# A change to a kernel

A Trainium2 kernel in raw Bass for eight cores. Each change is traced through the code before it is run; then its result is given, and at the end why.

## The inputs

From the reference program:

~~~python
D_MODEL = 1024
BATCH = 1
SEQ = 1024
DEPTH = 1
CHUNK = 64
N_META = 16
N_HEADS = 8
HEAD_DIM = 64
V_HEAD_DIM = 2 * HEAD_DIM
QK_COLS = N_HEADS * 2 * HEAD_DIM
ATTN_WIDTH = N_HEADS * V_HEAD_DIM
ROPE_DIMS = HEAD_DIM // 4
ROPE_THETA = 500000.0
Q_BLOCK = 128
NEG_INF = -1e30
CONV_WIDTH = D_MODEL
CONV_K = 31
SPLIT_IDX = [QK_COLS, 2 * QK_COLS, 2 * QK_COLS + ATTN_WIDTH,
             2 * QK_COLS + ATTN_WIDTH + 2 * CONV_WIDTH]
IN_COLS = 2 * QK_COLS + ATTN_WIDTH + 2 * CONV_WIDTH + 2 * D_MODEL
PEER_HEADS = 8
PEER_KEYS = 128
PEER_N = PEER_KEYS * PEER_KEYS
PEER_DKEY = 256
PEER_TOPK = 16
PEER_TOKEN_BLOCK = 128
LN_EPS = 1e-5
DEEPNORM_ALPHA = (2 * DEPTH) ** 0.25
DEEPNORM_BETA = (8 * DEPTH) ** -0.25
kernel_name = "hybrid_diffattn_conformer_peer_block"
~~~

The reference program's inputs, by name, type and shape, before any split over the cores:

~~~text
x: float32 [1, 1024, 1024]
meta: float32 [16, 1024]
ln_in_g: float32 [1024]
ln_in_b: float32 [1024]
w_in: float32 [1, 1024, 7168]
b_in: float32 [1, 7168]
lambda_q1: float32 [1, 64]
lambda_k1: float32 [1, 64]
lambda_q2: float32 [1, 64]
lambda_k2: float32 [1, 64]
subln_g: float32 [1, 128]
w_attn_proj: float32 [1, 1024, 1024]
dw_kernel: float32 [1, 31, 1024]
dw_bias: float32 [1, 1024]
conv_ln_g: float32 [1, 1024]
conv_ln_b: float32 [1, 1024]
w_conv_proj: float32 [1, 1024, 1024]
b_conv_proj: float32 [1, 1024]
w_out: float32 [1, 1024, 1024]
b_out: float32 [1, 1024]
ln1_g: float32 [1, 1024]
ln1_b: float32 [1, 1024]
peer_wq: float32 [1, 1024, 2048]
peer_subkeys: float32 [1, 8, 2, 128, 128]
peer_u: float32 [1, 16384, 1024]
peer_v: float32 [1, 16384, 1024]
ln2_g: float32 [1, 1024]
ln2_b: float32 [1, 1024]
~~~

## The kernel

This version passes the check below. Parts that the changes do not touch are left out, as marked.

~~~python
import math
import concourse.bass as bass
from concourse import mybir
F32 = mybir.dt.float32
F32R = mybir.dt.float32r
U32 = mybir.dt.uint32
ACT = mybir.ActivationFunctionType
ALU = mybir.AluOpType
AX = mybir.AxisListType
CORES = 8
P = 128
D = 1024
KD = D // P
# ... lines 14 to 20 left out
TAPS = 31
PAD = TAPS - 1
K = 16
KEYS = 128
HALF = 4
TILES = T // P + 1
BANK = 512
# ... lines 28 to 33 left out
OWN = PAD
META = PAD + T
COLS = PAD + L
C_QKV = 0
C_GLU = C_QKV + 12
C_QKV2 = C_GLU + 16
C_FILL = C_QKV2 + 12
FILL_GROUPS = [("gate", 0), ("gate", 1), ("conv", 0), ("gate", 2), ("conv", 1), ("gate", 3)]
C_ATTN = C_FILL + 4 * len(FILL_GROUPS)
C_OUT = C_ATTN + 8
C_QUERY = C_OUT + 8
C_U = C_QUERY + 16
C_V = C_U + 128
CHUNKS = C_V + 128
UGROUPS = 32
SEARCH = 2
PICKS = 33
BATCH = 4
# ... lines 52 to 58 stand in the diff
HIGHS = [(4, 5, 6, 7, 8, 9)] * 2 + [(4, 5, 6, 7, 8)] * 2
LOWS = [(10, 11, 12, 13, 14, 15)] * 2 + [(10, 11, 12, 13, 14)] * 2
SLOTS = 22
class Ring:
    def __init__(self):
        self.raw, self.hi, self.lo, self.landed, self.made = [], [], [], [], []
        self.raw_before, self.parts_before = [], []
        last, loads = {}, {}
        for i in range(CHUNKS):
            use = len([x for x in RUNS if x <= i]) - 1
            raws, his, los = RAWS[use], HIGHS[use], LOWS[use]
            first = RUNS[use] if use != 1 else 0
            split = i - first - len([x for x in WHOLE if first <= x < i])
            r, h, l = raws[(i - RUNS[use]) % len(raws)], his[split % len(his)], los[split % len(los)]
            self.raw.append(r), self.hi.append(h), self.lo.append(l)
            self.made.append(len([x for x in range(i + 1) if x not in WHOLE]))
            self.raw_before.append(last.get(r, (C_V - 1, False) if r in (16, 17) else None))
            self.parts_before.append(last.get(h))
            last[r] = (i, i not in WHOLE)
            if i not in WHOLE:
                last[h], last[l] = (i, False), (i, False)
            loads[r] = loads.get(r, 0) + 1
            self.landed.append(16 * loads[r])
class Chain:
    def __init__(self, eng, sem):
        self.eng, self.sem, self.n = eng, sem, 0
    def mark(self, ins):
        ins.then_inc(self.sem, 1)
        self.n += 1
        return self.n
    def then(self, ins):
        self.eng.wait_ge(self.sem, self.mark(ins))
# ... lines 91 to 96 left out
def encoder_block(nc, A, out):
    def sem(name):
        return nc.alloc_semaphore(name=name)
    base = 16512
    def place(name, shape, at, dt=F32):
        return nc.alloc_sbuf_tensor_at(name, shape, dt, offset=base + at)
    KB = 1024
    identity = place("identity", [P, P], 0)
    X = 512 + 64 * KB
    TAIL = X + 128 * KB
    HT = COLS * KD * 4
    KT = X + 2 * HT
    VA = KT + HALF * L * 4
    hT = place("hT", [P, 2, KD, COLS], X, F32R)
    hT_hi, hT_lo = hT[:, 0, :, :], hT[:, 1, :, :]
    kT = place("kT", [P, HALF, L], KT)
# ... lines 113 to 115 left out
    UP = W + 4 * KB
    u_pad = place("u_pad", [P, KD, PAD + P], UP)
    YC = UP + KD * (PAD + P) * 4
    y_conv = place("y_conv", [P, KD, P], YC)
    MK = YC + 4 * KB
    kmask = place("kmask", [P, L], MK, F32R)
    PR = MK + L * 4
    prob = place("prob", [P, 2, L], PR)
    slot_at = [512 + 4 * KB * j for j in range(16)] + [TAIL + 4 * KB, TAIL + 8 * KB, VA, VA + 4 * KB, VA + 14 * KB, PR + 4 * KB]
    raw_slot = [place(f"raw{j}", [P, D], x) for j, x in enumerate(slot_at)]
    part_slot = [place(f"part{j}", [P, D], x, F32R) for j, x in enumerate(slot_at)]
    ring = Ring()
# ... lines 128 to 130 left out
    qT = place("qT", [P, HALF, P], QT)
    o_all = place("o_all", [P, HEADS, P], QT + 2 * KB)
    SM = QT + 6 * KB + 64
    xin = place("xin", [P, 2, D], VA)
    xn = place("xn", [P, 2, D], VA + 8 * KB)
    ln_g = place("ln_g", [P, D], UP)
    ln_b = place("ln_b", [P, D], UP + 4 * KB)
    k_tok = place("k_tok", [P, 2, BANK], PR)
# ... lines 139 to 145 stand in the diff
    def beside(name, r):
        return place(name, [P, BANK], (X + r * COLS * 4 + 640 + 31) // 32 * 32)
    tg = [beside(f"tg{g}", KD + g) for g in range(4)]
    cd = [beside(f"cd{f}", KD + 4 + f) for f in range(2)]
    v_bias = [beside(f"v_bias{f}", KD + 6 + f) for f in range(2)]
    zT_hi, zT_lo = (x[:, :, 704:704 + P] for x in (hT_hi, hT_lo))
# ... lines 152 to 155 left out
    z = place("z", [P, KD, P], YC)
    o_sq = place("o_sq", [P, 2, HALF, P], YC)
# ... lines 158 to 168 left out
    h1T_hi = place("h1T_hi", [P, KD, P], TAIL + 4 * KB, F32R)
    h1T_lo = place("h1T_lo", [P, KD, P], TAIL + 8 * KB, F32R)
    hot1 = place("hot1", [P, 2, BATCH, KEYS], slot_at[9])
    hot2 = place("hot2", [P, 2, BATCH, KEYS], slot_at[15])
    c_hi = place("c_hi", [P, 2, 4, P], slot_at[9], F32R)
    c_lo = place("c_lo", [P, 2, 4, P], slot_at[15], F32R)
    picks = place("picks", [P, 3, P], TAIL + 12 * KB)
    h1T = place("h1T", [P, KD, P], X + 44 * KB)
# ... lines 177 to 207 left out
    taps = small("taps", [P, KD, TAPS])
    hmask = small("hmask", [P, PAD])
# ... lines 210 to 214 left out
    chan = small("chan", [P, 5, KD])
# ... lines 216 to 227 left out
    PS = nc.alloc_psum_tensor("ps", [P, 8, BANK], F32)
    raw_in = [sem(f"raw_in{j}") for j in range(SLOTS)]
    hi_made, lo_made, used = sem("hi_made"), sem("lo_made"), sem("used")
    first_in, rope_in, mask_in, param_in = sem("first_in"), sem("rope_in"), sem("mask_in"), sem("param_in")
    qkb_in, vb_in = sem("qkb_in"), sem("vb_in")
    x_first = [sem("x_first0"), sem("x_first1")]
    x_in = [sem("x_in0"), sem("x_in1")]
    x_used, ln_var, ln_std, ln_xn = sem("x_used"), sem("ln_var"), sem("ln_std"), sem("ln_xn")
# ... lines 236 to 242 stand in the diff
    at_tr, at_wt, at_o, at_oev = (sem("at_" + x) for x in ("tr", "wt", "o", "oev"))
    y_tr, y_ev, y_var, y_std, y_hat = (sem("y_" + x) for x in ("tr", "ev", "var", "std", "hat"))
    z_tr, z_s, z_hi, z_lo = (sem("z_" + x) for x in ("tr", "s", "hi", "lo"))
    tgb_in, cdb_in, ga_ev, ga_th = (sem(x) for x in ("tgb_in", "cdb_in", "ga_ev", "ga_th"))
    o_small, o_var, o_std, o_norm = (sem("o_" + x) for x in ("small", "var", "std", "norm"))
    o_biased = sem("o_biased")
    o_tr, o_hi, o_lo = (sem("o_" + x) for x in ("tr", "hi", "lo"))
    m_done, m_tr, m_hi, m_lo, m_late = (sem("m_" + x) for x in ("done", "tr", "hi", "lo", "late"))
    o_late = sem("o_late")
    ln1_in, r_var, r_std, h1_done = (sem(x) for x in ("ln1_in", "r_var", "r_std", "h1_done"))
    h_tr, h_hi, h_lo, h_all = (sem("h_" + x) for x in ("tr", "hi", "lo", "all"))
    sub_in = sem("sub_in")
    qy_ev, qy_tr, qy_tev, qy_s, qy_sev = (sem("qy_" + x) for x in ("ev", "tr", "tev", "s", "sev"))
    cv_found, cv_exp, picked, p_tr, p_ev = (sem(x) for x in ("cv_found", "cv_exp", "picked", "p_tr", "p_ev"))
    ge, g_mm, g_ev = (sem(x) for x in ("ge", "g_mm", "g_ev"))
    hot_dve, hot_act, hot_bare = (sem(x) for x in ("hot_dve", "hot_act", "hot_bare"))
    vt, cf_done, ch, cl = sem("vt"), sem("cf_done"), sem("ch"), sem("cl")
    ln2_in, f_first, f_var, f_std = (sem(x) for x in ("ln2_in", "f_first", "f_var", "f_std"))
    f_done, f_out = sem("f_done"), sem("f_out")
    ATTN_ORDER = (2, 3, 0, 1, 6, 7, 4, 5)
    OUT_ORDER = (0, 1, 4, 5, 2, 3, 6, 7)
    def chunk_source(i):
        if C_ATTN <= i < C_OUT:
            return A["weights"][C_ATTN + ATTN_ORDER[i - C_ATTN]]
        if C_OUT <= i < C_QUERY:
            return A["weights"][C_OUT + OUT_ORDER[i - C_OUT]]
        if i < C_U:
            return A["weights"][i]
        return A["u"][i - C_U] if i < C_V else A["v"][i - C_V]
    def hi(i):
        return part_slot[ring.hi[i]][:, :]
    def lo(i):
        return part_slot[ring.lo[i]][:, :]
    def raw(i):
        return raw_slot[ring.raw[i]][:, :]
    five = PS[:, 0:5, :].rearrange("p b c -> p (b c)")
    S = [five[:, 0:L], five[:, 5 * BANK - L:5 * BANK]]
    REST = L - 2 * BANK
    KEY_RUNS = [[(0, BANK), (BANK, BANK), (2 * BANK, REST)], [(REST, BANK), (REST + BANK, BANK), (0, REST)]]
    W_AT = [(5, j * P) for j in range(4)] + [(6, P + j * P) for j in range(3)] + [(5, 0), (5, P)]
    W_RUNS = [(0, 4), (4, 3), (7, 2)]
    AHEAD = (2, 2)
# ... lines 285 to 290 stand in the diff
    def ln_cols(j):
        if j < TILES - 1:
            return [(0, P, OWN + j * P)]
        return [(0, PAD, 0), (PAD, M, META)]
    def ln_bank(f):
# ... lines 296 to 304 left out
    def qkv_first(half):
        return C_QKV2 if half else C_QKV
    def qkv_done(eng, half, u):
        first = qkv_first(half)
        if u == 0:
            eng.wait_ge(used, first + 4)
        elif u == TILES:
            eng.wait_ge(used, first + 8)
        elif u == 2 * TILES:
            eng.wait_ge(used, first + 12)
# ... lines 315 to 318 left out
    with nc.Block() as block:
        @block.sync
        def _(sp):
            sp.dma_start(xin[:, 0, :], A["x"][0]).then_inc(x_first[0], 16)
            for dst, src in ((ln_g[:, :], row(A["ln_in_g"])), (ln_b[:, :], row(A["ln_in_b"])),
                             (identity[:, :], A["identity"])):
                sp.dma_start(dst, src).then_inc(first_in, 16)
            for i in range(CHUNKS):
                if i == C_ATTN:
                    sp.wait_ge(at_o, HEADS)
                if ring.raw_before[i] is not None:
                    before, was_raw = ring.raw_before[i]
                    sp.wait_ge(lo_made if was_raw else used, ring.made[before] if was_raw else before + 1)
                sp.dma_start(raw(i), chunk_source(i)).then_inc(raw_in[ring.raw[i]], 16)
# ... lines 333 to 343 left out
        def _(pool):
            for dst, src in ((cos_t[:, :, :], A["rope_cos"]), (sin_t[:, :, :], A["rope_sin"])):
                pool.dma_start(dst, src).then_inc(rope_in, 16)
            for j in range(2, TILES):
# ... lines 348 to 350 left out
                else:
                    pool.dma_start(xin[0:PAD + M, j % 2, :], A["halo_meta"]).then_inc(x_in[j % 2], 16)
                if j == 2:
                    pool.dma_start(qk_bias[:, :], row(A["qk_bias"][0])).then_inc(qkb_in, 16)
            for dst, src in ((mask_raw[:, :], A["kmask"]), (qsel_raw[:, :], A["qsel"])):
                pool.dma_start(dst, src).then_inc(mask_in, 16)
            for dst, src in ((chan[:, :, :], A["chan"]), (taps[:, :, :], A["taps"]), (hmask[:, :], A["hmask"]),
# ... lines 358 to 360 left out
                pool.dma_start(dst, src).then_inc(param_in, 16)
            pool.wait_ge(at_o, HALF)
            pool.dma_start(qk_bias[:, :], row(A["qk_bias"][1])).then_inc(qkb_in, 16)
            pool.wait_ge(used, C_FILL)
# ... lines 365 to 368 left out
            for dst, name, count in ((cd, "b_conv_proj", cdb_in), (v_bias, "v_bias", vb_in), (out_bias, "b_out", ln1_in),
                                     (ln1_g, "ln1_g", ln1_in), (ln1_b, "ln1_b", ln1_in)):
                bias_rows(dst, name, range(2), count)
            pool.wait_ge(used, C_OUT + 6)
            pool.dma_start(sub[:, :, :], A["subkeys"]).then_inc(sub_in, 16)
        @block.tensor
        def _(pe):
            def three(dst, w_hi, w_lo, x_hi, x_lo, first, last):
                nc.tensor.matmul(dst, w_hi, x_hi, start=first, stop=False)
                nc.tensor.matmul(dst, w_hi, x_lo, start=False, stop=False)
                return nc.tensor.matmul(dst, w_lo, x_hi, start=False, stop=last)
            def project(dst, x_hi, x_lo, first_chunk, quarters=range(4), halves=None):
                for q in quarters:
# ... lines 382 to 384 left out
                    pe.wait_ge(lo_made, ring.made[c])
                    for e in range(2):
                        k = 2 * q + e
                        w = slice(e * BANK, e * BANK + BANK)
                        ins = three(dst, x_hi[:, k, :], x_lo[:, k, :], hi(c)[:, w], lo(c)[:, w], k == 0, k == KD - 1)
                    ins.then_inc(used, 1)
            def whole(dst, xs, c, first, last):
                pe.wait_ge(raw_in[ring.raw[c]], ring.landed[c])
                for e in range(2):
                    ins = nc.tensor.matmul(dst, xs[e], raw(c)[:, e * BANK:e * BANK + BANK], start=first and e == 0,
                                           stop=last and e == 1)
                ins.then_inc(used, 1)
# ... lines 397 to 408 left out
            def turn_ln(j):
# ... lines 410 to 413 left out
                    pe.wait_ge(ln_lo, 2 * j)
                for f in range(2):
                    for k in range(4):
                        ins = nc.tensor.transpose(PS[:, ln_bank(f), k * P:k * P + n],
                                                  src[0:n, (4 * f + k) * P:(4 * f + k + 1) * P], identity[0:n, 0:n])
# ... lines 419 to 437 stand in the diff
                g, q = divmod(x, 4)
                conv = FILL_GROUPS[g][0] == "conv"
                if g == len(FILL_GROUPS) - 1:
                    pe.wait_ge(at_ex, 4 * HALF)
                elif g and q == 0:
# ... lines 443 to 447 left out
            def qkv_unit(half, u):
# ... lines 449 to 451 left out
                first = qkv_first(half) + (0 if u == 0 else 4 if u <= TILES else 8)
# ... lines 453 to 457 left out
                for q in range(4):
                    c = first + q
                    pe.wait_ge(lo_made, ring.made[c])
                    for e in range(2):
                        k = 2 * q + e
                        w = slice(e * BANK, e * BANK + BANK)
                        ins = three(PS[0:n, bank, :], hT_hi[:, k, c0:c0 + n], hT_lo[:, k, c0:c0 + n],
                                    hi(c)[:, w], lo(c)[:, w], k == 0, k == KD - 1)
                    if one:
                        ins.then_inc(used, 1)
                if not one:
                    ins.then_inc(pj, 1)
            def turn_qk(half, u):
# ... lines 471 to 474 left out
                for h in range(HALF):
# ... lines 476 to 478 left out
            def scores(half, h):
                g = half * HALF + h
                if h:
                    pe.wait_ge(at_ex, 2 * g - 1)
                for m in range(2):
                    r = slice(m * HD, m * HD + HD)
# ... lines 485 to 492 left out
            def turn_weights(half, h, runs):
                g = half * HALF + h
# ... lines 495 to 508 left out
            def sum_values(half, h):
                g = half * HALF + h
# ... lines 511 to 520 left out
            for half in range(2):
                if half == 0:
                    pe.wait_ge(ln_lo, 2)
                else:
                    pe.wait_ge(at_ex, 2 * HALF)
                    pe.wait_ge(at_wt, 3 * HALF)
                for u in range(2 * TILES + 1):
                    if half == 0 and 1 <= u <= TILES:
                        if u < TILES:
                            turn_ln(u)
                        pe.wait_ge(ln_lo, 2 * u)
                    qkv_unit(half, u)
# ... lines 533 to 539 stand in the diff
                pe.wait_ge(v_ev, (half + 1) * TILES)
                pe.wait_ge(tk_ev, (half + 1) * 10)
                if half == 0:
                    pe.wait_ge(ln_lo, 2 * TILES)
                    pe.wait_ge(mask_made, 2)
                scores(half, 0)
# ... lines 546 to 549 left out
                fill = branch_piece if half else glu_piece
                ahead = AHEAD[half]
                for x in range(ahead):
                    fill(x)
                for h in range(HALF):
                    if h + 1 < HALF:
# ... lines 556 to 559 left out
                    fill(4 * h + ahead)
                    turn_weights(half, h, [2])
                    fill(4 * h + ahead + 1)
                    sum_values(half, h)
                    if h + 1 < HALF:
                        fill(4 * h + ahead + 2)
                        fill(4 * h + ahead + 3)
            for x in range(4 * HALF + AHEAD[1] - 2, 4 * len(FILL_GROUPS)):
                branch_piece(x)
            pe.wait_ge(at_oev, HEADS)
            for f in range(2):
# ... lines 571 to 573 left out
                for k in range(HALF):
                    ins = nc.tensor.transpose(PS[:, 6 + f, k * P:k * P + P], o_all[:, f * HALF + k, :], identity[:, :])
                ins.then_inc(o_tr, 1)
            def early(dst, x_hi, x_lo, first_chunk, first, last):
                for e in range(2):
                    c = first_chunk + e
                    pe.wait_ge(lo_made, ring.made[c])
                    for y in range(2):
                        k, w = 2 * e + y, slice(y * BANK, y * BANK + BANK)
                        ins = three(dst, x_hi[:, k, :], x_lo[:, k, :], hi(c)[:, w], lo(c)[:, w], first and k == 0,
                                    last and k == 3)
                    ins.then_inc(used, 1)
            def late(dst, x, first_chunk, first, last):
# ... lines 587 to 672 left out
            def second(i, f):
                b, j = divmod(i, 4)
                c = C_V + i
                pe.wait_ge(lo_made, ring.made[c])
# ... lines 677 to 679 left out
            for b in range(KEYS // 4):
# ... lines 681 to 683 left out
                for i in range(4 * b, 4 * b + 4):
                    if i < KEYS - 2:
                        second(i, 0)
                        second(i, 1).then_inc(used, 1)
            second(KEYS - 2, 0)
            second(KEYS - 1, 0).then_inc(f_first, 1)
            for i in (KEYS - 2, KEYS - 1):
                second(i, 1).then_inc(used, 1)
        @block.scalar
        def _(act):
            made = 0
            def high(upto):
                nonlocal made
                for i in range(made, min(upto, CHUNKS)):
                    if i in WHOLE:
                        continue
                    act.wait_ge(raw_in[ring.raw[i]], ring.landed[i])
                    if ring.parts_before[i] is not None:
                        act.wait_ge(used, ring.parts_before[i][0] + 1)
                    nc.scalar.activation(hi(i), raw(i), ACT.Copy).then_inc(hi_made, 1)
                made = max(made, min(upto, CHUNKS))
            c = Chain(act, act_chain)
            def ln_moments(j):
# ... lines 707 to 711 left out
                nc.scalar.activation(mv[0:n, u, 0:1], total, ACT.Copy, scale=1.0 / D)
                c.then(nc.scalar.activation(shift, total, ACT.Copy, scale=-1.0 / D))
                c.then(nc.scalar.activation(xn[0:n, u, :], xin[0:n, u, :], ACT.Square, bias=shift, accum_out=square))
                nc.scalar.activation(std[0:n, u, 1:2], square, ACT.Sqrt, bias=eps[0:n, :],
                                     scale=1.0 / D).then_inc(ln_std, 1)
# ... lines 717 to 720 left out
            def high_ln(j):
                for f in range(2):
                    act.wait_ge(ln_tr, 2 * j + f + 1)
                    for r0, n, c0 in ln_cols(j):
                        ins = nc.scalar.activation(hT_hi[:, 4 * f:4 * f + 4, c0:c0 + n],
                                                   half_tiles(ln_bank(f), f)[:, :, r0:r0 + n], ACT.Copy)
                    ins.then_inc(ln_hi, 1)
            def high_turned(dst, banks, turned, count, scale=1.0, halves=range(2)):
                for f in halves:
                    act.wait_ge(turned, f + 1)
# ... lines 731 to 739 stand in the diff
                for x in range(taken, min(upto, 2 * TAPS)):
                    if fused(x):
                        continue
                    k, q = divmod(x, 2)
                    if k >= 2:
                        act.wait_ge(conv_done, 2 * (k - 2) + q + 1)
                    for y in range(4):
                        j = 4 * q + y
                        src = u_pad[:, j, k:k + P]
                        if k == 0:
                            ins = nc.scalar.activation(y_conv[:, j, :], src, ACT.Identity, bias=chan[:, 2, j:j + 1],
                                                       scale=taps[:, j, 0:1])
                        else:
                            ins = nc.scalar.activation(prod[q][:, y, :], src, ACT.Copy, scale=taps[:, j, k:k + 1])
# ... lines 754 to 756 left out
            high(1)
            high_ln(0)
            high(2)
            root(1)
            high(4)
            act.wait_ge(eps_set, 1)
            ln_moments(2)
            def qk_copy(half, u):
# ... lines 765 to 767 left out
                if u == 0:
                    nc.scalar.activation(qT[:, :, :], src, ACT.Copy, scale=HD ** -0.5).then_inc(tk_ev, 1)
# ... lines 770 to 776 left out
            def exp_map(half, h, m):
                g = half * HALF + h
# ... lines 779 to 785 left out
                nc.scalar.activation(prob[:, m, :], S[m], ACT.Exp, bias=negmax[:, m:m + 1],
# ... lines 787 to 799 left out
            def gate_out(x):
                kind, g = FILL_GROUPS[x]
                if kind == "gate":
                    act.wait_ge(ga_ev, x + 1)
                    nc.scalar.activation(tg[g][:, :], tg[g][:, :], ACT.Tanh, scale=0.5).then_inc(ga_th, 1)
            def squares(f):
                act.wait_ge(o_biased, f + 1)
                nc.scalar.activation(o_sq[:, 1, :, :], o_all[:, f * HALF:f * HALF + HALF, :], ACT.Square,
                                     scale=2.0 ** -70).then_inc(o_small, 1)
            for half in range(2):
                first = qkv_first(half)
                fill = C_FILL if half else C_GLU
                if half:
                    act.wait_ge(u_masked, 1)
                high(first + 6)
                for u in range(2 * TILES + 1):
                    if half == 0 and 1 <= u < TILES:
                        high_ln(u)
                        if u + 2 < TILES:
                            ln_moments(u + 2)
                    if u == 0:
                        high(first + 10)
                    if u == TILES:
                        high(first + 12)
                    if u == TILES + 3:
                        high(fill + 2)
# ... lines 826 to 847 left out
                high(fill + 4)
                exp_map(half, 0, 0)
                exp_map(half, 0, 1)
                if half:
                    for f in range(2):
                        act.wait_ge(z_tr, f + 1)
                        for k in range(4 * f, 4 * f + 4):
                            ins = nc.scalar.activation(z[:, k, :], PS[:, 5 + f, (k % 4) * P:(k % 4 + 1) * P], ACT.Silu,
                                                       bias=chan[:, 4, k:k + 1], scale=chan[:, 3, k:k + 1])
                        ins.then_inc(z_s, 1)
                for h in range(HALF):
                    g = half * HALF + h
                    if half == 0:
                        glu_out(2 * h)
                    high(fill + 4 * h + AHEAD[half] + 6)
                    act.wait_ge(at_o, g)
                    weights_copy(g, range(2))
                    if h + 1 < HALF:
                        exp_map(half, h + 1, 0)
                    weights_copy(g, [2])
                    if h + 1 < HALF:
                        exp_map(half, h + 1, 1)
                    high(fill + 4 * h + AHEAD[half] + 8)
                    if half == 0:
                        glu_out(2 * h + 1)
                    elif h == 0:
                        act.wait_ge(used, C_FILL)
                        for f in range(2):
                            act.wait_ge(z_s, f + 1)
                            nc.scalar.activation(zT_hi[:, 4 * f:4 * f + 4, :], z[:, 4 * f:4 * f + 4, :],
                                                 ACT.Copy).then_inc(z_hi, 1)
                    elif h == 1:
                        squares(0)
# ... lines 881 to 883 left out
                    nc.scalar.activation(o_all[:, g, :], PS[:, 6, 0:P], ACT.Copy, scale=rr[:, g % 2, 0:1]).then_inc(at_oev, 1)
            high(C_FILL + 22)
            squares(1)
            high(C_ATTN)
            act.wait_ge(o_var, 1)
            nc.scalar.activation(o_ms[:, 1, :], o_ms[:, 1, :], ACT.Sqrt).then_inc(o_std, 1)
            high(C_ATTN + 2)
            high(C_ATTN + 3)
            high_turned(oT_hi, (6, 7), o_tr, o_hi, sub_g[:, 1:2], [0])
            act.wait_ge(o_tr, 2)
            nc.scalar.activation(oT_late[:, :, :], half_tiles(7, 1), ACT.Copy, scale=sub_g[:, 1:2]).then_inc(o_late, 1)
            high(C_ATTN + 4)
            gate_out(len(FILL_GROUPS) - 1)
            high(C_OUT + 1)
            high_turned(mT_hi, (2, 3), m_tr, m_hi, 0.5, [0])
            high(C_OUT + 4)
            act.wait_ge(m_tr, 2)
            nc.scalar.activation(mT_late[:, :, :], half_tiles(3, 1), ACT.Copy, scale=0.5).then_inc(m_late, 1)
            high(C_QUERY + 2)
# ... lines 903 to 905 left out
            def query_copy(g):
                act.wait_ge(used, C_QUERY + 4 * g + 4)
# ... lines 908 to 918 left out
            for g in range(4):
                high(C_QUERY + 4 * g + 8)
# ... lines 921 to 929 left out
            def scale_hots(b):
                act.wait_ge(hot_bare, batch_count(b))
                for x in range(BATCH):
                    y = BATCH * b + x
                    ins = nc.scalar.activation(hot2[:, b % 2, x, :], hot2[:, b % 2, x, :], ACT.Copy,
                                               scale=picks[:, 2, y:y + 1])
# ... lines 936 to 941 left out
            def high_coef(b):
                act.wait_ge(cf_done, b + 1)
                if b >= 2:
                    act.wait_ge(used, C_V + 4 * (b - 1))
                nc.scalar.activation(c_hi[:, b % 2, :, :], gate_tab[:, 4 * b:4 * b + 4, :], ACT.Copy).then_inc(ch, 1)
            for i in range(C_V - C_U):
                n, q = divmod(i, 4)
                high(C_U + i + 5)
                if q == 3:
                    act.wait_ge(used, C_U + i + 1)
# ... lines 952 to 978 left out
        def _(dve):
            c = Chain(dve, chain)
            made = 0
            def low(upto):
                nonlocal made
                for i in range(made, min(upto, CHUNKS)):
                    if i in WHOLE:
                        continue
                    dve.wait_ge(hi_made, ring.made[i])
                    nc.vector.tensor_tensor(lo(i), raw(i), hi(i).bitcast(F32),
                                            ALU.subtract).then_inc(lo_made, 1)
                made = max(made, min(upto, CHUNKS))
# ... lines 991 to 994 left out
            def variance(n, u, count):
                c.then(nc.vector.bn_aggr(mv[0:n, u, :], stats[0:n, :, :].rearrange("p a b -> p (a b)")))
                nc.vector.tensor_scalar(std[0:n, u, 0:1], mv[0:n, u, 1:2], LN_EPS, None, ALU.add).then_inc(count, 1)
            def norm(j):
                n, u = LN_ROWS[j], j % 2
                dst = h_own[:, :] if j == 0 else xn[0:n, u, :]
# ... lines 1001 to 1007 left out
                nc.vector.scalar_tensor_tensor(dst, xin[0:n, u, :], mv[0:n, u, 0:1], ln_g[0:n, :], ALU.subtract,
                                               ALU.mult).then_inc(x_used, 1)
# ... lines 1010 to 1012 left out
                nc.vector.scalar_tensor_tensor(dst, dst, std[0:n, u, 1:2], ln_b[0:n, :], ALU.mult,
                                               ALU.add).then_inc(ln_xn, 1)
            def low_ln(j):
                for f in range(2):
                    dve.wait_ge(ln_hi, 2 * j + f + 1)
                    for r0, n, c0 in ln_cols(j):
                        ins = nc.vector.tensor_tensor(hT_lo[:, 4 * f:4 * f + 4, c0:c0 + n],
                                                      half_tiles(ln_bank(f), f)[:, :, r0:r0 + n],
                                                      hT_hi[:, 4 * f:4 * f + 4, c0:c0 + n].bitcast(F32), ALU.subtract)
                    ins.then_inc(ln_lo, 1)
            def low_turned(dst, high_part, banks, high_made, count, scale, halves=range(2)):
                for f in halves:
                    k = slice(4 * f, 4 * f + 4)
                    dve.wait_ge(high_made, f + 1)
# ... lines 1027 to 1048 stand in the diff
            def add_taps(upto):
                nonlocal taken
                for x in range(taken, min(upto, 2 * TAPS)):
                    k, q = divmod(x, 2)
                    if k >= 2:
                        dve.wait_ge(conv_done, 2 * (k - 2) + q + 1)
                    if fused(x):
                        for j in range(4 * q, 4 * q + 4):
                            ins = nc.vector.scalar_tensor_tensor(y_conv[:, j, :], u_pad[:, j, k:k + P],
                                                                 taps[:, j, k:k + 1], y_conv[:, j, :], ALU.mult,
                                                                 ALU.add)
                    else:
                        dve.wait_ge(tap_done, len([z for z in range(x + 1) if not fused(z)]))
                        y = y_conv[:, 4 * q:4 * q + 4, :]
                        ins = nc.vector.tensor_tensor(y, y, prod[q][:, :, :], ALU.add)
# ... lines 1064 to 1067 left out
            low(1)
            low_ln(0)
            low(2)
            norm(1)
            low(4)
            def qk_out(half, u):
# ... lines 1074 to 1079 left out
                bias = qk_bias[0:n, (0 if u == 0 else BANK):(BANK if u == 0 else D)]
                x = k_tok[0:n, u % 2, :]
                nc.vector.tensor_tensor(x, PS[0:n, u % 4, :], bias, ALU.add).then_inc(qk_ev, 1)
# ... lines 1083 to 1087 left out
                for j, (a, b) in enumerate(((r1, cs), (r2, sn), (r2, cs), (r1, sn))):
                    ins = nc.vector.tensor_tensor(rot[0:n, j, :, :], a, b, ALU.mult)
                c.then(ins)
                nc.vector.tensor_tensor(r1, rot[0:n, 0, :, :], rot[0:n, 1, :, :], ALU.subtract)
                nc.vector.tensor_tensor(r2, rot[0:n, 2, :, :], rot[0:n, 3, :, :], ALU.add).then_inc(qk_rope, 1)
            def maxima(half, h):
                g = half * HALF + h
# ... lines 1095 to 1097 left out
            def mix(half, h):
# ... lines 1099 to 1103 left out
                nc.vector.scalar_tensor_tensor(rr[:, g % 2, 1:2], rr[:, g % 2, 1:2], sums[:, g % 2, 0:1], lam[:, 5:6],
                                               ALU.mult, ALU.mult).then_inc(at_rr, 1)
                dve.wait_ge(at_rr, g + 1)
                nc.vector.scalar_tensor_tensor(prob[:, 1, :], prob[:, 1, :], rr[:, g % 2, 1:2], prob[:, 0, :],
                                               ALU.mult, ALU.add).then_inc(at_mix, 1)
            def branch_add(x):
                kind, g = FILL_GROUPS[x]
                dst = tg[g] if kind == "gate" else cd[g]
                dve.wait_ge(tgb_in, 64)
                dve.wait_ge(cdb_in, 32)
                dve.wait_ge(used, C_FILL + 4 * x + 4)
                nc.vector.tensor_tensor(dst[:, :], PS[:, fill_bank(x), :], dst[:, :], ALU.add).then_inc(ga_ev, 1)
            def mean_squares(f):
                hs = slice(f * HALF, f * HALF + HALF)
                dve.wait_ge(vb_in, 32)
                dve.wait_ge(at_oev, f * HALF + HALF)
                o2 = o_all[:, hs, :].rearrange("p h e -> p (h e)")
                nc.vector.scalar_tensor_tensor(o2, v_bias[f][:, :], lam[:, 4:5], o2, ALU.mult,
                                               ALU.add).then_inc(o_biased, 1)
                dve.wait_ge(o_biased, f + 1)
                c.then(nc.vector.tensor_scalar(o_sq[:, 0, :, :], o_all[:, hs, :], O_LIMIT, -O_LIMIT, ALU.min, ALU.max))
                c.then(nc.vector.tensor_tensor(o_sq[:, 0, :, :], o_sq[:, 0, :, :], o_sq[:, 0, :, :], ALU.mult))
                nc.vector.tensor_reduce(o_ms[:, 0, hs], o_sq[:, 0, :, :], AX.X, ALU.add)
                dve.wait_ge(o_small, f + 1)
                c.then(nc.vector.tensor_reduce(o_ms[:, 3, hs], o_sq[:, 1, :, :], AX.X, ALU.add))
            for half in range(2):
                first = qkv_first(half)
                fill = C_FILL if half else C_GLU
                if half == 1:
                    dve.wait_ge(u_done, KD)
                    nc.vector.tensor_tensor(u_pad[:, :, 0:PAD], u_pad[:, :, 0:PAD],
                                            hmask[:, :].unsqueeze(1).to_broadcast([P, KD, PAD]),
                                            ALU.mult).then_inc(u_masked, 1)
                    dve.wait_ge(at_tr, 3 * HALF)
                low(first + 6)
                low(first + 8)
                dve.wait_ge(qkb_in, 16 * (half + 1))
                dve.wait_ge(rope_in, 32)
                for u in range(2 * TILES + 1):
# ... lines 1143 to 1146 left out
                    if u == 1:
                        low(first + 10)
                    if u == TILES:
                        low(first + 12)
                    if u == TILES + 3:
                        low(fill + 2)
# ... lines 1153 to 1156 left out
                    if half == 1 and u == 2 * TILES:
                        dve.wait_ge(y_ev, 2)
                        moments(y_tok, P, 0, y_var)
                        dve.wait_ge(y_std, 1)
                        c.then(nc.vector.reciprocal(std[:, 0, 1:2], std[:, 0, 1:2]))
                        nc.vector.tensor_scalar(y_tok[:, :], y_tok[:, :], mv[:, 0, 0:1], std[:, 0, 1:2], ALU.subtract,
                                                ALU.mult).then_inc(y_hat, 1)
                if half == 0:
# ... lines 1165 to 1170 stand in the diff
                    c.then(nc.vector.tensor_tensor(lam[:, 2:3], lam[:, 0:1], lam[:, 1:2], ALU.subtract))
# ... lines 1172 to 1183 stand in the diff
                    low(fill + 4 * h + AHEAD[half] + 4)
# ... lines 1185 to 1193 stand in the diff
                        low(fill + 4 * h + AHEAD[half] + 6)
                    if half == 1 and h == 0:
                        for f in range(2):
                            k = slice(4 * f, 4 * f + 4)
                            dve.wait_ge(z_hi, f + 1)
# ... lines 1199 to 1202 left out
                    if half == 1 and h == 2:
                        dve.wait_ge(ln1_in, 96)
                        for f in range(2):
                            w = slice(f * BANK, f * BANK + BANK)
                            nc.vector.scalar_tensor_tensor(h_own[:, w], h_own[:, w], ALPHA, out_bias[f][:, :], ALU.mult,
                                                           ALU.add).then_inc(halved, 1)
# ... lines 1209 to 1217 stand in the diff
            mean_squares(1)
            low(C_FILL + 23)
            c.then(nc.vector.tensor_scalar(o_ms[:, 2, :], o_ms[:, 3, :], 2.0 ** -60, None, ALU.is_ge))
            nc.vector.tensor_scalar(o_ms[:, 0, :], o_ms[:, 0, :], 1.0 / P, LN_EPS, ALU.mult, ALU.add)
            c.then(nc.vector.tensor_scalar(o_ms[:, 4, :], o_ms[:, 2, :], -1.0, 1.0, ALU.mult, ALU.add))
            nc.vector.scalar_tensor_tensor(o_ms[:, 1, :], o_ms[:, 3, :], 1.0 / P, o_ms[:, 2, :], ALU.mult, ALU.mult)
            c.then(nc.vector.tensor_tensor(o_ms[:, 0, :], o_ms[:, 0, :], o_ms[:, 4, :], ALU.mult))
            nc.vector.tensor_tensor(o_ms[:, 1, :], o_ms[:, 1, :], o_ms[:, 0, :], ALU.add).then_inc(o_var, 1)
            c.then(nc.vector.scalar_tensor_tensor(o_ms[:, 4, :], o_ms[:, 2, :], 2.0 ** -70, o_ms[:, 4, :], ALU.mult,
                                                  ALU.add))
            c.then(nc.vector.scalar_tensor_tensor(o_ms[:, 4, :], o_ms[:, 3, :], 2.0 ** -12, o_ms[:, 4, :], ALU.is_lt,
                                                  ALU.mult))
            low(C_ATTN)
            dve.wait_ge(o_std, 1)
            c.then(nc.vector.reciprocal(o_ms[:, 2, :], o_ms[:, 1, :]))
            c.then(nc.vector.tensor_tensor(o_ms[:, 2, :], o_ms[:, 2, :], o_ms[:, 4, :], ALU.mult))
            for f in range(2):
                hs = slice(f * HALF, f * HALF + HALF)
                nc.vector.tensor_tensor(o_all[:, hs, :], o_all[:, hs, :],
                                        o_ms[:, 2, hs].unsqueeze(2).to_broadcast([P, HALF, P]),
                                        ALU.mult).then_inc(o_norm, 1)
            branch_add(HALF)
            branch_add(HALF + 1)
            low(C_ATTN + 3)
            low_turned(oT_lo, oT_hi, (6, 7), o_hi, o_lo, sub_g[:, 1:2], [0])
            low(C_ATTN + 7)
            dve.wait_ge(ga_th, 4)
            for f in range(2):
                ins = nc.vector.scalar_tensor_tensor(cd[f][:, :], tg[2 + f][:, :], 1.0, cd[f][:, :], ALU.add, ALU.mult)
            c.then(ins)
            for f in range(2):
                w = slice(f * BANK, f * BANK + BANK)
                low(C_OUT + 2 if f else C_ATTN + 8)
                dve.wait_ge(used, C_ATTN + 4 * f + 4)
                c.then(nc.vector.scalar_tensor_tensor(merged[:, w], tg[f][:, :], 1.0, PS[:, f, :], ALU.add, ALU.mult))
                nc.vector.tensor_tensor(merged[:, w], merged[:, w], cd[f][:, :], ALU.add).then_inc(m_done, 1)
                if f:
                    low(C_OUT + 4)
                else:
                    low(C_OUT + 1)
                    low_turned(mT_lo, mT_hi, (2, 3), m_hi, m_lo, 0.5, [0])
            dve.wait_ge(halved, 3)
            for f in range(2):
                w = slice(f * BANK, f * BANK + BANK)
                low(C_QUERY + f + 1)
                dve.wait_ge(used, C_OUT + 2 * f + 6)
                c.then(nc.vector.tensor_tensor(res[:, w], PS[:, 4 + f, :], h_own[:, w], ALU.add))
# ... lines 1265 to 1267 left out
            for f in range(2):
# ... lines 1269 to 1274 left out
                nc.vector.scalar_tensor_tensor(h1[:, w], res[:, w], std[:, 0, 1:2], ln1_b[f][:, :], ALU.mult,
                                               ALU.add).then_inc(h1_done, 1)
# ... lines 1277 to 1296 left out
            def search(x):
# ... lines 1298 to 1338 left out
                elif x == 28:
# ... lines 1340 to 1342 left out
                    nc.vector.tensor_tensor(pick[:, 2, :, :], pick[:, 2, :, :],
                                            gs[:, 1, :].unsqueeze(2).to_broadcast([P, HEADS, K]),
                                            ALU.mult).then_inc(picked, 1)
# ... lines 1346 to 1361 left out
            def coef(b):
                dve.wait_ge(vt, b + 1)
                g4 = gate_tab[:, 4 * b:4 * b + 4, :]
                nc.vector.tensor_tensor(g4, half_tiles(2 + b % 2, 0), g4, ALU.mult).then_inc(cf_done, 1)
# ... lines 1366 to 1394 left out
            for f in range(2):
                if f == 1:
                    dve.wait_ge(used, CHUNKS)
# ... lines 1398 to 1403 left out
            for f in range(2):
# ... lines 1405 to 1410 left out
                nc.vector.scalar_tensor_tensor(final[:, w], final[:, w], std[:, 0, 1:2], ln2_b[:, w], ALU.mult,
                                               ALU.add).then_inc(f_done, 1)
def _layout(inputs):
# ... lines 1414 to 1427 left out
    value, gate = stationary(w[:, q3:q3 + D]), stationary(w[:, q3 + D:q3 + 2 * D])
    parts = []
    for half in range(2):
# ... lines 1431 to 1467 left out
        before = flat[core * P - PAD:core * P] if core else np.concatenate([meta[:PAD - M], meta])
# ... lines 1469 to 1496 left out
~~~

## The check

Each version is built for the chip and then run in the instruction-level simulator with its race detector on. The run must end, and the outputs must be finite and agree with the reference within bounds. A version can fail by a data race, a semaphore race, a deadlock, NaN or inf, wrong values, a read of memory that it has not written, or a refusal by the build. The simulator fills memory that was never written with NaN and refuses most reads of bytes that still belong to an earlier tile. The race detector takes semaphore waits and drains, with what follows from them, as order. Queue order serves between TensorE's matmuls and transposes, except in the row-tile case below; on another engine it does not order a compute instruction's write after an earlier compute instruction's read, whatever the distance. It also counts as data races, when nothing orders them, two engines on one PSUM bank and 32-partition quadrant, reads included; two matmuls from different row tiles of one tiling mode into one bank and quadrant; and two Pool instructions in which different Q7 cores both read or both write the same 16 partitions, the cores being counted from each operand's start partition. A wait on an engine's compute instruction covers its earlier compute instructions. Most reads of SBUF or PSUM bytes last written under another tensor's name are refused, padding included.

## Change 1, to the kernel above

~~~diff
--- before.py
+++ after.py
@@ -52,7 +52,7 @@
 BATCHES = P // BATCH
 GATES = [36 + 5 * b // 2 for b in range(BATCHES)]
 COEFS = 120
-WHOLE = [C_ATTN + x for x in (0, 1, 4, 5)] + [C_OUT + x for x in (4, 5, 6, 7)] + list(range(C_U + SEARCH + 4, C_U + SEARCH + 34))
+WHOLE = [C_GLU + x for x in range(16)] + [C_ATTN + x for x in (0, 1, 4, 5)] + [C_OUT + x for x in (4, 5, 6, 7)] + list(range(C_U + SEARCH + 4, C_U + SEARCH + 34))
 BATCHES = P // BATCH
 RUNS = [0, C_ATTN, C_U, C_V]
 RAWS = [(0, 1, 2, 3), (18, 19, 20, 21, 0, 1, 2, 3), (0, 1, 2, 3), (0, 1, 2, 3, 16, 17)]
@@ -139,7 +139,7 @@
     rot = place("rot", [P, 4, 8, ROT], PR + 4 * KB)
     glu_t = place("glu_t", [P, 2, PAD + P], YC)
     glu_a = place("glu_a", [P, 2, PAD + P], YC + 1280)
-    glu_parts = place("glu_parts", [P, 2, PAD + P], YC + 2560)
+    h_whole = place("h_whole", [P, KD, PAD + P], slot_at[14])
     prod = [place("prod0", [P, 4, P], PR + 5 * KB), place("prod1", [P, 4, P], QT + 4 * KB)]
     mask_raw = place("mask_raw", [P, L], QT + 2 * KB)
     qk_bias = place("qk_bias", [P, D], WT)
@@ -236,7 +236,7 @@
     ln_tr, ln_hi, ln_lo = sem("ln_tr"), sem("ln_hi"), sem("ln_lo")
     chain, act_chain, eps_set = sem("chain"), sem("act_chain"), sem("eps_set")
     halved, mask_made, lam_sum, lam_exp = sem("halved"), sem("mask_made"), sem("lam_sum"), sem("lam_exp")
-    glu_copied, glu_sum, glu_ev, u_done, u_masked = sem("glu_copied"), sem("glu_sum"), sem("glu_ev"), sem("u_done"), sem("u_masked")
+    h_made, glu_sum, glu_ev, u_done, u_masked = (sem(x) for x in ("h_made", "glu_sum", "glu_ev", "u_done", "u_masked"))
     tap_done, conv_done = sem("tap_done"), sem("conv_done")
     pj, qk_ev, qk_rope, tk, tk_ev, v_ev = (sem(x) for x in ("pj", "qk_ev", "qk_rope", "tk", "tk_ev", "v_ev"))
     at_s, at_mx, at_ex, at_rr, at_mix = (sem("at_" + x) for x in ("s", "mx", "ex", "rr", "mix"))
@@ -285,6 +285,8 @@
     FILL = 7
     def fill_bank(g):
         return FILL if g < len(FILL_GROUPS) - 1 else 4
+    def glu_bank(value):
+        return PS[:, FILL, value * 256:value * 256 + PAD + P]
     def half_tiles(bank, f, n=P):
         return PS[:, bank, :].rearrange("p (k c) -> p k c", k=4)[:, :, 0:n]
     LN_ROWS = [P] * 8 + [PAD + M]
@@ -419,19 +421,16 @@
                     ins.then_inc(ln_tr, 1)
             pe.wait_ge(first_in, 48)
             def glu_piece(x):
-                n = PAD + P
-                if x:
-                    pe.wait_ge(glu_copied, x)
+                j, value = divmod(x, 2)
+                if x == 0:
+                    pe.wait_ge(h_made, 1)
+                if j and not value:
+                    pe.wait_ge(glu_sum, j)
                 c = C_GLU + x
-                pe.wait_ge(lo_made, ring.made[c])
-                both = PS[:, FILL, 0:2 * n].rearrange("p (s t) -> p s t", s=2)
+                pe.wait_ge(raw_in[ring.raw[c]], ring.landed[c])
                 for k in range(KD):
-                    w = slice(k * P, k * P + P)
-                    if k == KD - 1:
-                        nc.tensor.matmul(PS[:, FILL, 0:n], lo(c)[:, w], hT_hi[:, k, 0:n], start=False, stop=False)
-                    ins = nc.tensor.matmul(both, hi(c)[:, w], hT[:, :, k, 0:n], start=k == 0, stop=k == KD - 1)
-                    if k < KD - 1:
-                        nc.tensor.matmul(PS[:, FILL, 0:n], lo(c)[:, w], hT_hi[:, k, 0:n], start=False, stop=False)
+                    ins = nc.tensor.matmul(glu_bank(value), raw(c)[:, k * P:k * P + P], h_whole[:, k, :], start=k == 0,
+                                           stop=k == KD - 1)
                 ins.then_inc(used, 1)
             own_hi, own_lo = (x[:, :, OWN:OWN + P] for x in (hT_hi, hT_lo))
             def branch_piece(x):
@@ -533,7 +532,7 @@
                     if half == 1 and u == 2 * TILES - 1:
                         pe.wait_ge(conv_done, 2 * (TAPS - 1))
                         pe.wait_ge(at_oev, HALF)
-                        pe.wait_ge(glu_copied, 2 * KD)
+                        pe.wait_ge(glu_sum, KD)
                         turn(y_conv[:, :, :].rearrange("p k t -> p (k t)"), (6, 7), y_tr)
                     if 1 <= u <= 10:
                         turn_qk(half, u - 1)
@@ -731,9 +730,11 @@
                     nc.scalar.activation(dst[:, 4 * f:4 * f + 4, :], half_tiles(banks[f], f), ACT.Copy,
                                          scale=scale).then_inc(count, 1)
             def glu_out(j):
-                act.wait_ge(glu_sum, 2 * j + 1)
-                nc.scalar.activation(glu_t[:, j % 2, :], glu_t[:, j % 2, :], ACT.Tanh,
-                                     scale=0.5).then_inc(glu_ev, 1)
+                act.wait_ge(used, C_GLU + 2 * j + 2)
+                if j >= 2:
+                    act.wait_ge(u_done, j - 1)
+                nc.scalar.activation(glu_t[:, j % 2, :], glu_bank(0), ACT.Tanh, scale=0.5,
+                                     bias=chan[:, 1, j:j + 1]).then_inc(glu_ev, 1)
             taken = 0
             def tap_products(upto):
                 nonlocal taken
@@ -1027,22 +1028,15 @@
                     nc.vector.scalar_tensor_tensor(dst[:, k, :], half_tiles(banks[f], f), scale,
                                                    high_part[:, k, :].bitcast(F32), ALU.mult,
                                                    ALU.subtract).then_inc(count, 1)
-            def glu_add(x):
-                j, value = divmod(x, 2)
-                dve.wait_ge(used, C_GLU + x + 1)
+            def glu_value(j):
+                dve.wait_ge(glu_ev, j + 1)
                 if j >= 2:
                     dve.wait_ge(u_done, j - 1)
-                dst = (glu_a if value else glu_t)[:, j % 2, :]
-                if x:
-                    dve.wait_ge(glu_sum, x)
-                nc.vector.tensor_copy(glu_parts[:, :, :], PS[:, FILL, 0:2 * (PAD + P)]
-                                      .rearrange("p (s t) -> p s t", s=2)).then_inc(glu_copied, 1)
-                dve.wait_ge(glu_copied, x + 1)
-                nc.vector.scalar_tensor_tensor(dst, glu_parts[:, 0, :], chan[:, 1 - value, j:j + 1],
-                                               glu_parts[:, 1, :], ALU.add, ALU.add).then_inc(glu_sum, 1)
+                nc.vector.tensor_scalar(glu_a[:, j % 2, :], glu_bank(1), chan[:, 0, j:j + 1], None,
+                                        ALU.add).then_inc(glu_sum, 1)
             def glu_mix(j):
                 dve.wait_ge(glu_ev, j + 1)
-                dve.wait_ge(glu_sum, 2 * j + 2)
+                dve.wait_ge(glu_sum, j + 1)
                 nc.vector.scalar_tensor_tensor(u_pad[:, j, :], glu_t[:, j % 2, :], 1.0, glu_a[:, j % 2, :], ALU.add,
                                                ALU.mult).then_inc(u_done, 1)
             taken = 2
@@ -1165,6 +1159,7 @@
                     dve.wait_ge(param_in, 9 * 16)
                     c.then(nc.vector.tensor_tensor(lamp[:, :, :], lamv[:, 0:4:2, :], lamv[:, 1:4:2, :], ALU.mult))
                     nc.vector.tensor_reduce(lam[:, 0:2], lamp[:, :, :], AX.X, ALU.add).then_inc(lam_sum, 1)
+                    nc.vector.tensor_scalar(chan[:, 1, :], chan[:, 1, :], 0.5, None, ALU.mult)
                     nc.vector.tensor_scalar(taps[:, :, :], taps[:, :, :], 0.5, None, ALU.mult).then_inc(halved, 1)
                     nc.vector.tensor_scalar(sub_g[:, 1:2], sub_g[:, 0:1], 1.0 - LAM_INIT, None, ALU.mult)
                     dve.wait_ge(lam_exp, 1)
@@ -1172,12 +1167,13 @@
                     c.then(nc.vector.tensor_scalar(lam[:, 3:4], lam[:, 2:3], LAM_INIT, None, ALU.add))
                     nc.vector.tensor_scalar(lam[:, 5:6], lam[:, 3:4], -1.0, None, ALU.mult)
                     c.then(nc.vector.tensor_scalar(lam[:, 4:5], lam[:, 3:4], -1.0, 1.0, ALU.mult, ALU.add))
+                if half == 0:
+                    dve.wait_ge(used, C_GLU)
+                    nc.vector.tensor_tensor(h_whole[:, :, :], hT_hi[:, :, 0:PAD + P].bitcast(F32),
+                                            hT_lo[:, :, 0:PAD + P].bitcast(F32), ALU.add).then_inc(h_made, 1)
                 maxima(half, 0)
                 if half == 0:
-                    glu_add(0)
-                low(fill + 3)
-                if half == 0:
-                    glu_add(1)
+                    glu_value(0)
                 low(fill + 4)
                 mix(half, 0)
                 for h in range(HALF):
@@ -1185,9 +1181,8 @@
                     if h + 1 < HALF:
                         maxima(half, h + 1)
                     if half == 0:
-                        glu_add(4 * h + 2)
+                        glu_value(2 * h + 1)
                         low(fill + 4 * h + 7)
-                        glu_add(4 * h + 3)
                         glu_mix(2 * h)
                     else:
                         branch_add(h)
@@ -1209,9 +1204,8 @@
                     if h + 1 < HALF:
                         mix(half, h + 1)
                         if half == 0:
-                            glu_add(4 * h + 4)
+                            glu_value(2 * h + 2)
                             low(fill + 4 * h + 8)
-                            glu_add(4 * h + 5)
                     if half == 0:
                         glu_mix(2 * h + 1)
             low(C_FILL + 22)
~~~

### Trace

1. The diff, hunk by hunk.
 - `WHOLE` gains the 16 GLU chunks 12..27 (C_GLU = 12, C_QKV2 = 28), which alters every `Ring` table.
 - `glu_parts` goes. `h_whole` [P, 8, 158] fp32 appears at `slot_at[14]`.
 - `glu_copied` gives way to `h_made`.
 - `glu_bank(value)` names bank 7 at columns 0..157 or 256..413.
 - `glu_piece` becomes plain fp32 matmuls on `raw(c)` and `h_whole`, and waits on `h_made`, `glu_sum` and `raw_in`.
 - The PE wait before turning `y_conv` becomes `glu_sum >= KD`.
 - `glu_out` reads PSUM itself, after `used` and `u_done`.
 - `glu_add` becomes `glu_value`, one call per j, behind `glu_ev`. `glu_mix` waits `glu_sum >= j + 1`.
 - `chan[:, 1, :]` is halved.
 - DVE builds `h_whole` before `maxima(half, 0)`. The calls in the head loop are reordered.

2. Do the bytes of `h_whole` collide with ring parts? It takes 8*158*4 = 5056 bytes, which is slot 14 and 960 bytes of slot 15. In run 0, `LOWS` is (10..15), so the low parts of split numbers 4, 5, 10 and 11 live there, all belonging to chunks 0..11. DVE writes `h_whole` after `dve.wait_ge(used, C_GLU)`, when those reads are done. The next low parts in slots 14 and 15 are split 16 and 17, chunks 32 and 33. The last half-0 call visible on DVE is `low(fill + 4 * h + AHEAD[half] + 6)` = low(32) at h = 3, which stops at chunk 31. low(34) comes in half 1 after `dve.wait_ge(u_done, KD)`, which implies `used >= 28` through `glu_ev`. The overlay is ordered.

3. Are the sources of `h_whole` ready? Columns 0..157 are the halo and own tile. `hT_lo` is DVE's own earlier output, so a real wait is needed. PE waits `ln_lo >= 18` at u = TILES before it raises `used` to 12, and DVE waits on that. `hT_hi` was waited through `ln_hi`. The `beside` tensors start at byte 640 of a row, column 160, beyond 157.

4. Is the new matmul legal? Stationary is raw [128, 128] fp32, moving is [128, 158] fp32, output 158 fp32 columns inside bank 7. `whole()` likewise feeds raw fp32 chunks. The value group starts after the gate group has finished. Its start clears bits over the bank but, as the Trainium skill's PSUM page states, not data, so the gate columns survive. Legal.

5. Does bank 7 see two engines at once? ACT reads columns 0..157 after `used >= C_GLU + 2j + 2`, so both pieces are complete. DVE reads after `glu_ev >= j + 1`, so ACT is out. PE starts the next pair after `pe.wait_ge(glu_sum, j)`, which DVE raises only after its own read, behind ACT's. All three are in series.

6. Is the halved `chan[:, 1]` visible to ACT? It precedes the `h_made` instruction on DVE; PE waits on `h_made`, and ACT waits on `used` from those pieces. A wait on a later DVE instruction covers it.

7. The removed block dropped the `lo_made` release of GLU raw slots. What releases them now? `last[r] = (i, i not in WHOLE)` stores False, so SP runs `sp.wait_ge(used, before + 1)`. Run 0 uses raw slots (0, 1, 2, 3) with i % 4. Chunk 16 follows 12 and needs `used >= 13`. Chunk 24 follows 20 and needs 21. Chunk 28, the first QKV2 chunk, follows 24 in slot 0 and needs `used >= 25`. `used` is 12 at the start of GLU and piece x takes it to 13 + x, so chunk 28 can load only after piece 12.

8. First trip, h = 0. PE runs pieces 0 and 1 after `h_made`. ACT runs two `exp_map`s, then glu_out(0) at `used >= 14`, giving `glu_ev` = 1. DVE glu_value(0) gives `glu_sum` = 1. PE piece 2 may then go, and piece 3 follows. ACT's `high(fill + 4 * h + AHEAD[half] + 8)` is high(22), where all chunks are whole and skipped. glu_out(1) runs at `used >= 16`, and DVE glu_value(1) gives `glu_sum` = 2. This trip flows.

9. Middle trip, h = 1. The two calls on ACT are high(24) and high(26), both empty. glu_out(2) needs `u_done >= 1`, from glu_mix(0) already issued. glu_out(3) and glu_value(3) follow. At the end PE runs pieces 8 and 9 behind `glu_sum >= 4`. This trip flows too.

10. Trip h = 2. ACT starts with glu_out(4), then high(12 + 8 + 2 + 6) = high(28), empty. After the weight copies and `exp_map(half, 3, 1)` comes high(12 + 8 + 2 + 8) = high(30). That includes chunks 28 and 29, which are not in WHOLE, so ACT runs `act.wait_ge(raw_in[ring.raw[28]], ring.landed[28])`, slot 0 at 16*8 = 128. Only after it does the program reach `glu_out(2 * h + 1)` = glu_out(5).

11. Can chunk 28 land by then? SP needs `used >= 25`, that is, GLU piece 12 finished. Piece 12 has j = 6, value 0, and runs `pe.wait_ge(glu_sum, 6)`. The sixth `glu_sum` is glu_value(5), which opens with `dve.wait_ge(glu_ev, 6)`. The sixth `glu_ev` is glu_out(5), which stands behind high(30) on ACT's queue. The circle is ACT high(30) → SP load 28 → PE piece 12 → DVE glu_value(5) → ACT glu_out(5).

12. Could a left-out line break the circle? An earlier `high` on ACT would meet the same `raw_in` wait, and the load is gated by `used` whoever asks. Wherever PE places piece 12, it carries the `glu_sum` wait. Before the change, chunk 28's load waited on `lo_made` of chunk 24, not on the use of that piece; that release is what went away.

13. Weighing: memory, banks and operands hold up in steps 2 to 6. The cycle in step 11 contains no timing choice and is met in half 0 before any output. The forecast is that ACT, SP, PE and DVE stop waiting on one another in the third head of half 0.

Verdict before the run: it deadlocks (chance of passing: 3 in 100).

### Result

The version deadlocked.

~~~text
DeadlockException: Deadlock detected!
simulate(): machine quiescent with 5 timeline(s) still parked — deadlock:
  Core 0: PE waits for DVE, DVE waits for ACT, ACT waits for SP, SP waits for PE.
  Core 0: PE is stuck at I-1913 (EventSemaphore, just before kernel.py:432): glu_sum (Sem150) is 5 and must be >= 6. DVE I-7688 (TensorScalarPtr, kernel.py:1035) would add 1, but comes 1 instruction after I-7687, where DVE is stuck; 2 more instructions would add to it.
  Core 0: DVE is stuck at I-7687 (EventSemaphore, just before kernel.py:1035): glu_ev (Sem151) is 5 and must be >= 6. ACT I-5729 (Activation, kernel.py:736) would add 1, but comes 5 instructions after I-5722, where ACT is stuck; 2 more instructions would add to it.
  Core 0: ACT is stuck at I-5722 (EventSemaphore, just before kernel.py:702): raw_in0 (Sem100) is 112 and must be >= 128. SP I-256 (DMACopy, kernel.py:334) would add 16, but SP is stuck at it; 66 more instructions would add to it.
  Core 0: SP is stuck at I-256 (DMACopy, kernel.py:334): used (Sem124) is 24 and must be >= 25. PE I-1921 (Matmult, kernel.py:432) would add 1, but comes 8 instructions after I-1913, where PE is stuck; 327 more instructions would add to it.
  Core 0: PL is stuck at I-939 (DMACopy, kernel.py:365): at_o (Sem169) is 3 and must be >= 4. PE I-1973 (Matmult, kernel.py:516) would add 1, but comes 52 instructions after I-1913, where PE is stuck; 4 more instructions would add to it.
~~~

## Trying a fix

Steps 10 and 11 found this circle. The message matches: glu_sum 5 of 6, glu_ev 5 of 6, raw_in0 112 of 128 and used 24 of 25. A repair can run glu_out(5) before high(30). The same slip stands at h = 3: high(32) needs used >= 28 ahead of weight copies that piece 15 likely awaits.

~~~diff
--- before.py
+++ after.py
@@ -861,5 +861,6 @@
                     if half == 0:
                         glu_out(2 * h)
-                    high(fill + 4 * h + AHEAD[half] + 6)
+                    else:
+                        high(fill + 4 * h + AHEAD[half] + 6)
                     act.wait_ge(at_o, g)
                     weights_copy(g, range(2))
@@ -869,7 +870,9 @@
                     if h + 1 < HALF:
                         exp_map(half, h + 1, 1)
-                    high(fill + 4 * h + AHEAD[half] + 8)
+                    if half:
+                        high(fill + 4 * h + AHEAD[half] + 8)
                     if half == 0:
                         glu_out(2 * h + 1)
+                        high(fill + 4 * h + AHEAD[half] + 8)
                     elif h == 0:
                         act.wait_ge(used, C_FILL)
~~~

In half 0, glu_out(5) now precedes high(30), so pieces 12 and 13 free raw slots 0 and 1. Chunks 30 to 33 are split by high(34), after the last weight copies and glu_out(7). DVE's low(30) before glu_value(7) needs only chunks 28 and 29; low(31) comes after it. Half 1 keeps its order. The risk is a left-out wait, or a race or wrong value that the deadlock hid in the new GLU path. Chance of passing: 84 in 100.

The patched version passed the check.

The run confirms that the deadlock is gone; it was not run on a chip. The patch cures the circle and keeps the GLU change. It gives up the early splitting of chunks 30 and 31, which now follows glu_out(7). The h = 3 hunk rests on a guess, "likely awaits", at the left-out lines of `turn_weights`, and no run tested it alone. The printed code shows no other place to mend.

## Why change 1 failed

The rule is the code's own semaphore waits: an engine that waits for a refill must first issue whatever work of its own the release of that slot depends on. Before the change, the load of chunk 28 followed `lo_made` of chunk 24, which the DVE could give without PE's piece 12, so a prefetch ahead of `glu_out(2 * h + 1)` was harmless.

A chip would likely hang too (not run): the Trainium skill's page on debugging hangs names unsatisfiable semaphore waits as a hang cause.

The trace in hindsight. The forecast before the first run was right. Steps 7, 10 and 11 decided it.

Step 2 has a false line: "The last half-0 call visible on DVE is `low(fill + 4 * h + AHEAD[half] + 6)` = low(32)". That call stands in the `else` arm with `branch_add(h)`, so it runs in half 1; the last in half 0 is `low(fill + 4 * h + 7)` = low(31), ending at chunk 30. The overlay argument still holds, since chunk 32's low part comes in half 1. Step 1 overstates too: `WHOLE` does not alter every `Ring` table, since `raw` and `landed` follow from the chunk's number, `RUNS` and `RAWS` alone. Step 7 opens with a slip: the block removed from `glu_piece` held a wait on `lo_made`, not a release; the new `WHOLE` line takes the release away, as the rest of that step shows. Step 3's byte 640 is only a lower bound, because `beside` rounds the address up to a multiple of 32; its conclusion holds.

The deadlock alone does not settle steps 2 to 6 for the later trips, but the patched version keeps `h_whole`, `glu_bank` and the matmul operands as they are and passes, so it bears out their conclusions.

To carry over. When a change moves a buffer's release from an early stage to a later consumer, as here from `lo_made` to `used`, recompute every prefetch that waits for the refill and check that no engine queues it ahead of work that this consumer needs.
